# A change to a kernel

A Trainium2 kernel in raw Bass. Each change is traced through the code before it is run; then its result is given, and at the end why.

## The inputs

From the reference program:

~~~python
D_MODEL = 1024
BATCH = 1
SEQ = 512
DEPTH = 2
BRANCH_WIDTH = 512
N_BRANCH = 3
EPS = 1e-6
NEG_BIG = -1e30
HG_HEADS = 4
HG_DIM = 128
HG_CHUNK = 64
AT_HEADS = 4
AT_DIM = 128
IDX_HEADS = 8
IDX_DIM = 64
TOPK_MAX = 256
Q_BLOCK = 128
ROPE_THETA = 10000.0
S5_GROUP = 16
S5_GROUPS = BRANCH_WIDTH // S5_GROUP
S5_STATE = 64
IN_SPLITS = (
    HG_HEADS * HG_DIM, HG_HEADS * HG_DIM, HG_HEADS * HG_DIM, BRANCH_WIDTH,
    AT_HEADS * AT_DIM, AT_DIM, AT_DIM, BRANCH_WIDTH,
    IDX_HEADS * IDX_DIM, IDX_DIM, IDX_HEADS,
    BRANCH_WIDTH, BRANCH_WIDTH,
    N_BRANCH * D_MODEL,
)
N_IN = 4 * BRANCH_WIDTH + (2 * BRANCH_WIDTH + 2 * AT_DIM) + (IDX_HEADS * IDX_DIM + IDX_DIM + IDX_HEADS) + 2 * BRANCH_WIDTH + N_BRANCH * D_MODEL
kernel_name = "hybrid_hgrn2_dsa_s5_gated_trunk"
_drawn_inputs = setup_inputs
def setup_inputs(seed: int = 0) -> dict:
    key = jax.random.key(seed)
    ks = jax.random.split(key, 26)
    f32 = jnp.float32
    L, D, W, G, P = DEPTH, D_MODEL, BRANCH_WIDTH, S5_GROUPS, S5_STATE
    nrm = lambda k, shape, s: jax.random.normal(k, shape, f32) * s
    x = nrm(ks[0], (BATCH, SEQ, D), 1.0)
    c = nrm(ks[1], (BATCH, D), 1.0)
    offsets = jax.random.randint(ks[2], (BATCH, 1), 0, 1024, dtype=jnp.int32)
    positions = (offsets + jnp.arange(SEQ, dtype=jnp.int32)[None, :]).astype(jnp.int32)
    n_idx = jnp.arange(P, dtype=f32)
    return {
        "x": x,
        "c": c,
        "positions": positions,
        "ada_w": nrm(ks[3], (L, D, 3 * D), 0.5 * D ** -0.5),
        "ada_b": nrm(ks[4], (L, 3 * D), 0.02),
        "norm_g": 1.0 + nrm(ks[5], (L, D), 0.01),
        "w_in": nrm(ks[6], (L, D, N_IN), D ** -0.5),
        "hg_lb_logits": nrm(ks[7], (L, HG_HEADS * HG_DIM), 0.1),
        "hg_onorm_g": 1.0 + nrm(ks[8], (L, HG_DIM), 0.01),
        "at_qnorm_g": 1.0 + nrm(ks[9], (L, AT_DIM), 0.01),
        "at_knorm_g": 1.0 + nrm(ks[10], (L, AT_DIM), 0.01),
        "s5_a_re": -0.5 + nrm(ks[11], (L, G, P), 0.01),
        "s5_a_im": math.pi * n_idx[None, None, :] + nrm(ks[12], (L, G, P), 0.01),
        "s5_log_dt": jax.random.uniform(ks[13], (L, G), f32, math.log(1e-3), math.log(1e-1)),
        "s5_b_re": nrm(ks[14], (L, G, P, S5_GROUP), (2.0 * S5_GROUP) ** -0.5),
        "s5_b_im": nrm(ks[15], (L, G, P, S5_GROUP), (2.0 * S5_GROUP) ** -0.5),
        "s5_c_re": nrm(ks[16], (L, G, S5_GROUP, P), (2.0 * P) ** -0.5),
        "s5_c_im": nrm(ks[17], (L, G, S5_GROUP, P), (2.0 * P) ** -0.5),
        "s5_d": nrm(ks[18], (L, W), 1.0),
        "s5_glu_w": nrm(ks[19], (L, W, W), W ** -0.5),
        "s5_glu_b": nrm(ks[20], (L, W), 0.02),
        "w_branch": nrm(ks[21], (L, N_BRANCH, W, D), W ** -0.5),
        "w_out": nrm(ks[22], (L, D, D), D ** -0.5),
    }
def setup_inputs(seed=0):
    import zlib
    import numpy as np
    out = dict(_drawn_inputs(seed))
    spreads = {}
    factors = {'ada_b': 3.398,
     'norm_g': 8.0,
     'hg_lb_logits': 6.075,
     'hg_onorm_g': 8.0,
     'at_qnorm_g': 8.0,
     'at_knorm_g': 8.0,
     's5_a_re': 64.0,
     's5_a_im': 64.0,
     's5_log_dt': 64.0,
     's5_b_re': 64.0,
     's5_b_im': 64.0,
     's5_c_re': 64.0,
     's5_c_im': 64.0,
     's5_glu_w': 2.673,
     's5_glu_b': 8.0}
    for name, (base, spread) in spreads.items():
        noise = np.random.default_rng([zlib.crc32(name.encode()), seed]).standard_normal(out[name].shape)
        drawn = base * np.exp(spread * noise) if base else spread * noise
        out[name] = __import__('jax').numpy.asarray(drawn.astype(out[name].dtype))
    for name, factor in factors.items():
        out[name] = (out[name] * factor).astype(out[name].dtype)
    return out
~~~

## The kernel

This version passes the check below. Parts that the changes do not touch are left out, as marked.

~~~python
import math
from contextlib import ExitStack
import numpy as np
import concourse.bass as bass
from concourse import mybir
F32 = mybir.dt.float32
F32R = mybir.dt.float32r
I32 = mybir.dt.int32
ALU = mybir.AluOpType
ACT = mybir.ActivationFunctionType
AX = mybir.AxisListType
P = 128
DEPTH, S, D, W = 2, 512, 1024, 512
ND = D // P
NT = S // P
NW = W // P
HEADS, HD = 4, 128
IH, IDIM = 8, 64
TOPK = 128
EPS = 1e-6
NEG_BIG = -1e30
TAKEN = -3e38
LEVELS = [1, 2, 4, 8, 16, 32, 64]
G, GC, SP_ = 32, 16, 64
QG = P // GC
CH = 8
NCH = S // CH
KC, NCOL = 4, 256
CHUNK = KC * NCOL
RAW_SLOTS, SPLIT_SLOTS = 4, 3
ATT_SCALE = 1.0 / math.sqrt(HD)
MAGIC = 12582912.0
INV2PI = 0.15915494309189535
PI_A, PI_B, PI_C = 6.28125, 0.0019350051879882812, 3.0199159819567018e-07
PI_IN = 3.1415925
HALF_PI = math.pi / 2
COLS = {"hq": (0, 512), "hf": (512, 512), "hv0": (1024, 256), "hv1": (1280, 256), "hg": (1536, 512), "q": (2048, 512),
        "kv": (2560, 256), "ag": (2816, 512), "iq": (3328, 512), "ikw": (3840, 72),
        "su": (3912, 512), "sg": (4424, 512), "mg": (4936, 3072)}
IKW = 72
def schedule():
    steps = [("xT", k) for k in range(ND)]
    steps += [("ada", 0, c) for c in range(24)]
    for l in range(DEPTH):
        todo = [("ada", l + 1, c) for c in range(24)] if l + 1 < DEPTH else []
        def more(n):
            out = todo[:n]
            del todo[:n]
            return out
        def hg(p, *parts):
            return [("hg", l, p, part) for part in parts]
        def idx(b, *heads):
            return [("idx", l, b, h) for h in heads]
        def s5(j, *parts):
            return [("s5", l, j, part) for part in parts]
        steps += [("h", l)]
        steps += [("tm", l, "iq"), ("tm", l, "ikw"), ("tm", l, "kv"), ("ikT", l)]
        steps += [("iqT", l, t) for t in range(1, NT)]
        steps += [("tm", l, "q"), ("cm", l, "hf", 0), ("cm", l, "hq", 0), ("kT", l)]
        steps += hg(0, 0) + idx(3, 0, 1) + hg(0, 1) + idx(3, 2, 3) + hg(0, 2) + [("tm", l, "hv0")]
        steps += hg(0, 3) + idx(3, 4, 5) + hg(0, 4) + idx(3, 6, 7) + hg(0, 5) + [("tm", l, "hv1")]
        steps += hg(0, 6) + [("qT", l, t) for t in range(NT)] + hg(0, 7, 8, 9, 10)
        steps += [("cm", l, "hg", 0), ("cm", l, "hf", 1), ("cm", l, "hq", 1)]
        steps += hg(1, 0) + idx(2, 0, 1) + hg(1, 1) + idx(2, 2, 3, 4) + hg(1, 2) + idx(2, 5, 6, 7)
        steps += hg(1, 3) + idx(1, 0, 1, 2) + hg(1, 4) + idx(1, 3, 4, 5) + hg(1, 5) + idx(1, 6, 7)
        steps += hg(1, 6, 7, 8, 9, 10) + [("cm", l, "hg", 1)]
        mg = [[("cm", l, f"mg{n}", j) for j in range(4)] for n in range(3)]
        wb = [[("cm", l, f"wb{n}", j) for j in range(4)] for n in range(3)]
        att = lambda b, part: [("att", l, b, part)]
        steps += att(0, 0) + [("topk", l, 1), ("cm", l, "su", 0)] + att(0, 1) + [("cm", l, "su", 1), ("s5u", l)]
        steps += att(1, 0) + [("topk", l, 2), mg[0][0]] + att(1, 1) + [wb[0][0]]
        steps += att(2, 0) + [("topk", l, 3), mg[0][1]] + att(2, 1) + [wb[0][1]]
        steps += att(3, 0) + [mg[0][2]] + att(3, 1) + [wb[0][2]]
        steps += s5(0, 0) + [mg[0][3]] + s5(0, 1) + [wb[0][3], ("cm", l, "ag", 0)] + s5(0, 2) + [("cm", l, "ag", 1)]
        steps += s5(0, 3) + s5(1, 0) + [mg[1][0]] + s5(1, 1) + [wb[1][0]] + s5(1, 2) + [mg[1][1]]
        steps += s5(1, 3) + s5(2, 0) + [wb[1][1]] + s5(2, 1) + [mg[1][2]] + s5(2, 2) + [wb[1][2]]
        steps += s5(2, 3) + s5(3, 0) + [mg[1][3]] + s5(3, 1) + s5(3, 2) + [wb[1][3]] + s5(3, 3)
        steps += [("gelu", l)]
        steps += [("cm", l, "glu", p) for p in range(2)]
        steps += [("cm", l, "sg", p) for p in range(2)]
        for j in range(4):
            steps += [mg[2][j]] + more(2) + [wb[2][j]] + more(2)
        steps += [("msplit", l)]
        for j in range(4):
            steps += [("cm", l, "wo", j)] + more(2)
            if l == DEPTH - 1 and j % 2:
                steps += [("outT", j // 2, t) for t in range(NT)]
        assert not todo
    return steps
def chunks_of(step):
    kind = step[0]
    if kind == "ada":
        _, l, c = step
        return [("ada_w", l, KC * (c % 2), NCOL * (c // 2), NCOL)]
    if kind == "tm":
        _, l, name = step
        col, width = COLS[name]
        return [("w_in", l, KC * kh, col + c0, min(NCOL, width - c0))
                for c0 in range(0, width, NCOL) for kh in range(2)]
    if kind == "cm":
        _, l, name, j = step
        if name[:2] == "wb":
            return [(name, l, 0, NCOL * j, NCOL)]
        if name == "glu":
            return [("s5_glu_w", l, 0, NCOL * j, NCOL)]
        if name == "wo":
            return [("w_out", l, KC * kh, NCOL * j, NCOL) for kh in range(2)]
        col = COLS["mg"][0] + D * int(name[2]) if name[:2] == "mg" else COLS[name][0]
        return [("w_in", l, KC * kh, col + NCOL * j, NCOL) for kh in range(2)]
    return []
STEPS = schedule()
CHUNKS = [(c, step[0] == "ada") for step in STEPS for c in chunks_of(step)]
FULL = [n for n, (c, _) in enumerate(CHUNKS) if c[4] == NCOL]
NARROW = [n for n, (c, _) in enumerate(CHUNKS) if c[4] != NCOL]
def first_chunks():
    first, n = {}, 0
    for step in STEPS:
        first[step] = n
        n += len(chunks_of(step))
    return first
FIRST = first_chunks()
def done_after():
    done, n = {}, 0
    for step in STEPS:
        if step[0] != "ada":
            n += len(chunks_of(step))
        done[step] = n
    return done
DONE = done_after()
class Banks:
    def __init__(self):
        self.uses, self.full = {}, {}
        count, done = [0] * 8, [0] * 8
        pair, ring = 0, 0
        for step in STEPS:
            kind = step[0]
            if kind == "tm":
                got = [((step, t), t, True) for t in range(NT)]
            elif kind == "cm":
                got = [((step, i), 2 * pair + i, True) for i in range(2)]
                pair ^= 1
            elif kind == "ada":
                got = [(("ada", step[1]), 7, False)] if step[2] == 0 else []
            elif kind == "h":
                got = [((step, 0), 7, False)]
            elif kind == "hg":
                got = [((step[:3], n), HG_BANKS[n], False) for n in HG_PARTS[step[3]]]
            else:
                got = []
                for n in BANKS_OF[kind](step) if kind in BANKS_OF else ():
                    got.append(((step[:3] if kind in ("att", "s5") else step, n), 4 + ring, False))
                    ring = (ring + 1) % 3
            for key, bank, by_chunk in got:
# ... lines 154 to 161 left out
BANKS_OF = {
# ... lines 163 to 166 left out
HG_LEV, HG_KT, HG_O, HG_ST, HG_SS = 0, 16, 18, 20, 26
HG_BANKS = [4 + n % 3 for n in range(16)] + [5, 6] + [4, 5] + [6, 0] * 3 + [6, 0]
HG_PARTS = [(2 * n, 2 * n + 1) for n in range(8)] + [(16, 17), (18, 19, 20, 21, 22, 23, 24, 25), (26, 27)]
BANKS = Banks()
VEC_COLS = 24 + 8 + 1 + 4 + 4
V_ADAB, V_NORM, V_ONORM, V_D, V_GLUB = 0, 24, 32, 33, 37
CONST_COLS = 1164
HG0 = 11936
ARENA = HG0 + 9984 + 2048
NPOW = CH + 1
def split_of():
    out, n = {}, 0
    for i, (_, is_ada) in enumerate(CHUNKS):
        if not is_ada:
            out[i] = n
            n += 1
    return out
SPLIT_NO = split_of()
SPLIT_CHUNK = sorted(SPLIT_NO)
ADA_NO = {n: i for i, n in enumerate(n for n in range(len(CHUNKS)) if n not in SPLIT_NO)}
def program(nc, wfull, wnarrow, x, cvec, pos, lblog, vecs, gains, s5v, s5m, consts, masks, out):
    x_scratch = nc.dram_tensor("x_scratch", (DEPTH, P, ND, S), F32, kind="Internal").ap()
    u_scratch = nc.dram_tensor("u_scratch", (DEPTH, NW, P, CH, NCH), F32, kind="Internal").ap()
    y_scratch = nc.dram_tensor("y_scratch", (DEPTH, NW, P, QG, NCH), F32, kind="Internal").ap()
    with ExitStack() as ctx:
        def sb(name, shape, dt=F32):
            return ctx.enter_context(nc.sbuf_tensor(name, shape, dt))
        def sem(name):
            return ctx.enter_context(nc.semaphore(name))
# ... lines 196 to 206 left out
        prod = sb("prod", [P, 2, S])
# ... lines 208 to 218 left out
        ada = sb("ada", [P, 2, NCOL])
# ... lines 220 to 222 left out
        def region(at, *shape):
            size = int(np.prod(shape))
            view = arena[:, at:at + size]
            if len(shape) > 1:
                names = "abcd"[:len(shape)]
                view = view.rearrange(f"p ({' '.join(names)}) -> p {' '.join(names)}",
                                      **dict(zip(names[1:], shape[1:])))
            return view
# ... lines 231 to 261 left out
        y_g = region(HG0 + 6144, NW, S)
# ... lines 263 to 285 left out
        bank = [ctx.enter_context(nc.psum_tensor(f"bank{n}", [P, S], F32)) for n in range(8)]
# ... lines 287 to 292 left out
        chunk_done = sem("chunk_done")
# ... lines 294 to 312 left out
        merged, m_hi_done, m_done = sem("merged"), sem("m_hi_done"), sem("m_done")
# ... lines 314 to 321 left out
        gl_sq, gl_arg, gl_sig, gl_split, gl_hi = (
            sem("gl_sq"), sem("gl_arg"), sem("gl_sig"), sem("gl_split"), sem("gl_hi"))
        glu_sig = sem("glu_sig")
        def wait_free(e, key):
            b, u = BANKS.uses[key]
            if u:
                e.wait_ge(bank_read[b], u)
            return bank[b]
        def wait_full(e, key):
            b, _ = BANKS.uses[key]
            where, value = BANKS.full[key]
            e.wait_ge(chunk_done if where == "chunk" else bank_full[where], value)
            return bank[b]
        def wait_read(e, key):
            b, u = BANKS.uses[key]
            e.wait_ge(bank_read[b], u + 1)
        def full(key):
            return bank_full[BANKS.uses[key][0]]
        def read(key):
            return bank_read[BANKS.uses[key][0]]
        block = ctx.enter_context(nc.Block())
        def wait_x(e, l, k):
            wait_read(e, (("xT", k), 0) if l == 0 else (("cm", l - 1, "wo", k // 2), k % 2))
        def gate_no(l, branch, i):
            return 12 * l + 4 * branch + i
        def sig_no(l, what, i):
            at = {"hg": 0, "mg0": 4, "ag": 12, "mg1": 16, "sg": 24, "mg2": 28}
            return 36 * l + at[what] + i
        def idx_no(l, b, h):
            return IH * (3 * l + 3 - b) + h
        def d_no(l, p, n):
            return 16 * (2 * l + p) + n
        def e_no(l, p, n):
            return 18 * (2 * l + p) + n
        def mrg_no(l, branch, k):
            return 2 * ND * l + ND * (branch - 1) + k
        SIGS = []
        for l in range(DEPTH):
            for name in ("hg", "mg0", "ag", "mg1", "sg", "mg2"):
                for j in range(2 if name[0] != "m" else 4):
                    SIGS += [(("cm", l, name if name[0] != "m" else "wb" + name[2], j), i) for i in range(2)]
        def y_unused(e, l, what):
            last = {"hg": ("cm", l - 1, "wb2", 3), "ag": ("cm", l, "wb0", 3), "gelu": ("cm", l, "wb1", 3),
                    "sg": ("cm", l, "glu", 1)}[what]
            if last in FIRST:
                e.wait_ge(chunk_done, DONE[last])
        ISC = {1: 0, 2: 256, 3: 640}
        ATT_LAST = [("att", l, NT - 1) for l in range(DEPTH)]
        @block.sync
        def _(sp):
            for a, b in ((cst, consts), (msk, masks), (vec, vecs), (gq, gains), (s5p, s5v), (posi, pos),
                         (lbt[:, 0:DEPTH], lblog), (cs[:, 0], cvec)):
                sp.dma_start(a[:] if not isinstance(a, bass.AP) else a, b).then_inc(const_in, 16)
            for t in range(NT):
                sp.dma_start(x_tm[:, t], x[t * P:(t + 1) * P, :]).then_inc(x_in, 16)
# ... lines 377 to 379 left out
            for step in STEPS:
# ... lines 381 to 395 left out
                def y_back(j):
                    wait_read(sp, (("s5", l, j), 6))
                    sp.dma_start(y_scratch[l, j], tt).then_inc(y_saved, 16)
                    sp.wait_ge(y_saved, 16 * (NW * l + j + 1))
                    for gg in range(QG):
                        sp.dma_start(y_cm[gg * GC:(gg + 1) * GC, j].rearrange("p (j n) -> p j n", j=CH),
                                     y_scratch[l, j, :, gg, :].rearrange("(j c) n -> c j n", j=CH)
                                     ).then_inc(ycm_in, 16)
# ... lines 404 to 412 left out
                if kind == "s5" and step[3] == 1:
# ... lines 414 to 416 left out
                    else:
                        wait_read(sp, (("s5", l, j - 1), 6))
                    for jj in range(CH):
                        sp.dma_start(u_j[jj * GC:(jj + 1) * GC], u_scratch[l, j, :, jj, :].rearrange(
                            "(g c) n -> c g n", g=QG)).then_inc(u_in, 16)
                    if j:
                        y_back(j - 1)
                if kind == "s5" and step[3] == 2:
                    j, key = step[2], step[:3]
                    wait_read(sp, (key, 0))
                    wait_read(sp, (key, 1))
                    sp.wait_ge(mt_clear, l + 1)
                    for jj in range(CH):
                        sp.dma_start(mt[jj * GC:(jj + 1) * GC, :, jj * GC:P],
                                     kt[0:GC, :, 0:(CH - jj) * GC]).then_inc(mt_in, 16)
                if kind == "gelu":
                    y_back(NW - 1)
                if kind == "cm" and step[2] == "glu" and step[3] == 1:
                    sp.wait_ge(ycm_in, 16 * QG * NW * (l + 1))
                    sp.dma_start(x_back, x_scratch[l]).then_inc(x_back_in, 16)
# ... lines 437 to 441 left out
            sp.wait_ge(out_saved, 16 * 2 * NT)
            sp.wait_ge(x_saved, 16 * DEPTH)
            sp.wait_ge(y_saved, 16 * NW * DEPTH)
        @block.gpsimd
        def _(pool):
            lo_no = [0]
            def low_parts(upto):
                while lo_no[0] < len(SPLIT_CHUNK) and SPLIT_CHUNK[lo_no[0]] < upto:
                    m = lo_no[0]
                    n = SPLIT_CHUNK[m]
                    width = CHUNKS[n][0][4]
                    pool.wait_ge(hi_done, m + 1)
                    hi, lo = w_hi[:, m % SPLIT_SLOTS, :, 0:width], w_lo[:, m % SPLIT_SLOTS, :, 0:width]
                    nc.gpsimd.tensor_tensor(lo, raw[:, n % RAW_SLOTS, :, 0:width], hi.bitcast(F32),
                                            ALU.subtract).then_inc(lo_done, 1)
                    lo_no[0] += 1
            for step in STEPS:
                kind, l = step[0], step[1]
                low_parts(FIRST[step] + len(chunks_of(step)) + 2)
                if kind == "s5" and step[3] == 0:
                    j = step[2]
                    gs = slice(QG * j, QG * (j + 1))
                    shape = [P, QG, CH, GC]
                    re, im = (pw[:, i, CH - 1::-1, gs].rearrange("p m g -> p g m").unsqueeze(3).broadcast_to(shape)
                              for i in range(2))
                    wv = wmat.rearrange("p g (j c) -> p g j c", j=CH)
                    pool.wait_ge(s5_small, NW * l + j + 1)
                    nc.gpsimd.tensor_tensor(wv, re, bbs[:, 0].unsqueeze(2).broadcast_to(shape), ALU.mult)
                    nc.gpsimd.tensor_tensor(wtp, im, bbs[:, 1].unsqueeze(2).broadcast_to(shape), ALU.mult
                                            ).then_inc(pool_step, 1)
                    pool.wait_ge(pool_step, NW * l + j + 1)
                    nc.gpsimd.tensor_tensor(wv, wv, wtp, ALU.add).then_inc(s5_pool, 1)
        @block.scalar
        def _(act):
            steps = [0]
            def then_wait(ins):
                steps[0] += 1
                ins.then_inc(act_step, 1)
                act.wait_ge(act_step, steps[0])
            hi = [0]
            def high_parts(upto):
                while hi[0] < len(SPLIT_CHUNK) and SPLIT_CHUNK[hi[0]] < upto:
                    m = hi[0]
                    n = SPLIT_CHUNK[m]
                    width = CHUNKS[n][0][4]
                    act.wait_ge(raw_full[n % RAW_SLOTS], 16 * (n // RAW_SLOTS + 1))
                    if m >= SPLIT_SLOTS:
                        act.wait_ge(chunk_done, m - SPLIT_SLOTS + 1)
                    nc.scalar.activation(w_hi[:, m % SPLIT_SLOTS, :, 0:width],
                                         raw[:, n % RAW_SLOTS, :, 0:width], ACT.Copy).then_inc(hi_done, 1)
                    hi[0] += 1
            act.wait_ge(const_in, 16 * 8)
            nc.scalar.activation(cs[:, 1], cs[:, 0], ACT.Sigmoid).then_inc(cs_sig, 1)
            act.wait_ge(ang_ready, 1)
            nc.scalar.activation(sin_t[:], sin_t[:], ACT.Sin).then_inc(rope_tab, 1)
            then_wait(nc.scalar.activation(cos_t[:], cos_t[:], ACT.Sin, scale=-1.0, bias=half_pi))
            act.wait_ge(lb_exp, 1)
            nc.scalar.activation(lbt[:, 2:2 + DEPTH], lbt[:, 2:2 + DEPTH], ACT.Exp).then_inc(rope_tab, 1)
            for step in STEPS:
                kind, l = step[0], step[1]
                high_parts(FIRST[step] + len(chunks_of(step)) + 2)
                if kind == "xT":
                    src = wait_full(act, (step, 0))
                    nc.scalar.activation(xm[:, step[1]], src[:], ACT.Copy).then_inc(read((step, 0)), 1)
                if kind == "h":
                    for k in range(ND):
                        wait_x(act, l, k)
                        if k >= 2:
                            act.wait_ge(sq_used, (ND - 1) * l + k - 1)
                        nc.scalar.activation(sq[:, k % 2], xm[:, k], ACT.Square).then_inc(sq_ready, 1)
                    src = wait_full(act, (step, 0))
                    nc.scalar.activation(rb, src[:], ACT.Ln, scale=1.0 / D, bias=eps).then_inc(read((step, 0)), 1)
                    wait_read(act, (step, 0))
                    nc.scalar.activation(rb, rb, ACT.Exp, scale=-0.5).then_inc(r_ready, 1)
                    if l:
                        act.wait_ge(chunk_done, DONE[step])
                    for k in range(ND):
                        act.wait_ge(t_ready, ND * l + k + 1)
                        nc.scalar.activation(h_hi[:, k], ht[:, k % 4], ACT.Identity,
                                             bias=mod[:, l, k:k + 1]).then_inc(hhi_done, 1)
# ... lines 522 to 585 left out
                if kind == "hg":
# ... lines 587 to 605 left out
                    if part == 9:
                        for i in range(2):
                            src = wait_full(act, (key, HG_O + i))
                            nc.scalar.activation(hk[:, i], src[:], ACT.Square).then_inc(hsq_ready, 1)
                    if part == 10:
                        for i in range(2):
# ... lines 612 to 616 left out
                if kind == "cm" and step[2] in ("hg", "ag", "sg", "mg0", "mg1", "mg2"):
# ... lines 618 to 625 left out
                    if name[0] != "m":
                        branch = {"hg": 0, "ag": 1, "sg": 2}[name]
                        for i in range(2):
                            n = gate_no(l, branch, 2 * j + i)
                            act.wait_ge(prod_ready, n + 1)
                            if i == 0 and j == 0:
                                y_unused(act, l, name)
                            nc.scalar.activation(y_hi[:, 2 * j + i], prod[:, n % 2], ACT.Copy).then_inc(y_hi_done, 1)
                if kind == "cm" and step[2] == "su":
                    for i in range(2):
# ... lines 636 to 641 left out
                if kind == "s5u":
                    wait_read(act, (("cm", l, "su", 1), 1))
                    act.dma_start(u_scratch[l].rearrange("q p j n -> p q (j n)"), up).then_inc(u_saved, 16)
                if kind == "s5":
                    j, part, key = step[2], step[3], step[:3]
                    if part == 0:
# ... lines 648 to 658 left out
                    if part == 1:
                        for q in range(2):
                            src = wait_full(act, (key, q))
                            if q == 0 and (l or j):
                                act.wait_ge(mt_in, 16 * CH * (NW * l + j))
                            nc.scalar.activation(kt[0:GC, 4 * q:4 * q + 4],
                                                 src[0:GC].rearrange("p (a b) -> p a b", a=4),
                                                 ACT.Copy).then_inc(read((key, q)), 1)
                        for q in range(2):
                            src = wait_full(act, (key, 2 + q))[:].rearrange("p (a b) -> p a b", a=4)
                            gs = slice(4 * q, 4 * q + 4)
                            nc.scalar.activation(wt1[:, gs], src, ACT.Copy)
                            nc.scalar.activation(wt2[:, gs, 0:SP_], src[:, :, SP_:P], ACT.Copy)
                            nc.scalar.activation(wt2[:, gs, SP_:P], src[:, :, 0:SP_], ACT.Copy, scale=-1.0
                                                 ).then_inc(read((key, 2 + q)), 1)
                    if part == 3:
                        src = wait_full(act, (key, 6))
                        nc.scalar.activation(tt, src[:].rearrange("p (g n) -> p g n", g=QG), ACT.Copy
                                             ).then_inc(read((key, 6)), 1)
                if kind == "gelu":
                    for k in range(NW):
                        act.wait_ge(gl_sq, NW * l + k + 1)
                        if k == 0:
                            y_unused(act, l, "gelu")
                        nc.scalar.activation(prod[:, k % 2], y_g[:, k], ACT.Square).then_inc(gl_arg, 1)
                        act.wait_ge(gl_sig, NW * l + k + 1)
                        nc.scalar.activation(prod[:, k % 2], prod[:, k % 2], ACT.Sigmoid,
                                             scale=2 * math.sqrt(2 / math.pi)).then_inc(gl_arg, 1)
                        act.wait_ge(gl_split, NW * l + k + 1)
                        nc.scalar.activation(y_hi[:, k], y_g[:, k], ACT.Copy).then_inc(gl_hi, 1)
                if kind == "cm" and step[2] == "glu":
                    for i in range(2):
                        k = 2 * step[3] + i
                        src = wait_full(act, (step, i))
                        if k >= 2:
                            act.wait_ge(glu_used, NW * l + k - 1)
                        nc.scalar.activation(prod[:, k % 2], src[:], ACT.Sigmoid,
                                             bias=vec[:, l, V_GLUB + k:V_GLUB + k + 1]).then_inc(read((step, i)), 1)
                if kind == "msplit":
                    for k in range(ND):
                        if k == 0:
                            act.wait_ge(chunk_done, DONE[("cm", l, "mg2", 3)])
                        act.wait_ge(merged, mrg_no(l, 2, k) + 1)
                        nc.scalar.activation(h_hi[:, k], xm[:, k], ACT.Copy).then_inc(m_hi_done, 1)
                if kind == "outT":
                    half, t = step[1], step[2]
                    src = wait_full(act, (step, 0))
                    nc.scalar.activation(o_tm[:, t, half * S:(half + 1) * S], src[:], ACT.Copy).then_inc(read((step, 0)), 1)
        @block.vector
        def _(dve):
            steps = [0]
            v = nc.vector
            def mark(ins):
                steps[0] += 1
                ins.then_inc(dve_step, 1)
                return steps[0]
            def after(n):
                dve.wait_ge(dve_step, n)
            def then_wait(ins):
                after(mark(ins))
            def reduce_angle(x_, t_):
                then_wait(v.tensor_scalar(t_, x_, INV2PI, MAGIC, ALU.mult, ALU.add))
                then_wait(v.tensor_scalar(t_, t_, MAGIC, None, ALU.subtract))
                for part in (PI_A, PI_B, PI_C):
                    then_wait(v.scalar_tensor_tensor(x_, t_, -part, x_, ALU.mult, ALU.add))
                then_wait(v.tensor_scalar(x_, x_, PI_IN, -PI_IN, ALU.min, ALU.max))
            def rotate(x1, x2, cos_, sin_, shape):
                size = int(np.prod(shape))
                names = "abcd"[:len(shape)]
                ta, tb = (rope[:, i, 0:size].rearrange(f"p ({' '.join(names)}) -> p {' '.join(names)}",
                                                       **dict(zip(names[1:], shape[1:]))) for i in range(2))
# ... lines 730 to 742 left out
            reduce_angle(sin_t[:], cos_t[:])
            v.scalar_tensor_tensor(cos_t[:], sin_t[:], -1.0, sin_t[:], ALU.mult, ALU.max).then_inc(ang_ready, 1)
            then_wait(v.tensor_tensor(lbt[:, 4], lbt[:, 0], lbt[:, 1], ALU.max))
            v.tensor_tensor(lbt[:, 2:4], lbt[:, 0:2], lbt[:, 4:5].broadcast_to([P, 2, NW]), ALU.subtract
                            ).then_inc(lb_exp, 1)
# ... lines 748 to 757 left out
            def s5_layer(l):
# ... lines 759 to 772 left out
                mark(v.tensor_copy(s5s[:, 6], ang[:, CH]))
                v.scalar_tensor_tensor(ab, ang, -1.0, ang, ALU.mult, ALU.max).then_inc(s5_ang, 1)
                dve.wait_ge(s5_trig, l + 1)
                mark(v.tensor_copy(s5s[:, 5], lnm[:, CH]))
# ... lines 777 to 793 left out
            def s5_quarter(l, j, step):
# ... lines 795 to 798 left out
                else:
                    wait_full(dve, (("s5", l, j - 1), 6))
                    dve.wait_ge(s5_pool, NW * l + j)
                b3 = [P, QG, GC]
# ... lines 803 to 814 left out
                def combine(out_, re, im, x_, y_, op, n):
                    shape = [P, QG, n, GC]
                    re, im = (a.rearrange("p m g -> p g m").unsqueeze(3).broadcast_to(shape) for a in (re, im))
                    x_, y_ = (a.unsqueeze(2).broadcast_to(shape) for a in (x_, y_))
                    t_ = wtmp[:, :, 0:n]
                    mark(v.tensor_tensor(out_, re, x_, ALU.mult))
                    then_wait(v.tensor_tensor(t_, im, y_, ALU.mult))
                    then_wait(v.tensor_tensor(out_, out_, t_, op))
# ... lines 823 to 827 left out
                reduce_angle(tang, tcos)
                v.scalar_tensor_tensor(tcos, tang, -1.0, tang, ALU.mult, ALU.max).then_inc(s5_tab_ang, 1)
            def s5_states(l, j, step):
                dve.wait_ge(s5_tab, NW * l + j + 1)
# ... lines 832 to 844 left out
            for step in STEPS:
# ... lines 846 to 866 left out
                if kind == "ada" and step[2] == 23:
                    src = wait_full(dve, ("ada", l))
                    v.tensor_tensor(mod[:, l], src[:, 0:24], vec[:, l, V_ADAB:V_ADAB + 24], ALU.add
                                    ).then_inc(read(("ada", l)), 1)
                    wait_read(dve, ("ada", l))
                    v.scalar_tensor_tensor(mod[:, l, 8:16], mod[:, l, 8:16], 1.0, vec[:, l, V_NORM:V_NORM + 8],
                                           ALU.add, ALU.mult).then_inc(mod_ready, 1)
                if kind == "h":
                    dve.wait_ge(r_ready, l + 1)
                    dve.wait_ge(mod_ready, l + 1)
                    def low(k):
                        dve.wait_ge(hhi_done, ND * l + k + 1)
                        v.scalar_tensor_tensor(h_lo[:, k], ht[:, k % 4], mod[:, l, k:k + 1],
                                               h_hi[:, k].bitcast(F32), ALU.add, ALU.subtract).then_inc(h_ready, 1)
                    for k in range(ND):
                        if k >= 4:
                            dve.wait_ge(h_ready, ND * l + k - 3)
                        v.scalar_tensor_tensor(ht[:, k % 4], xm[:, k], mod[:, l, 8 + k:9 + k], rb, ALU.mult, ALU.mult
                                               ).then_inc(t_ready, 1)
# ... lines 886 to 962 left out
                if kind == "topk":
# ... lines 964 to 969 left out
                    dve.wait_ge(rl_used, idx_no(l, b, IH - 1) + 1)
                    then_wait(v.tensor_tensor(diag, diag, cmin, ALU.min))
                    for r in range(TOPK // 8):
                        then_wait(v.max(top, wk if r else acc))
                        then_wait(v.match_replace(wk, top, wk if r else acc, TAKEN))
                    then_wait(v.tensor_scalar(acc, wk, -2e38, NEG_BIG, ALU.is_gt, ALU.mult))
                    v.tensor_tensor(diag, diag, cneg, ALU.min).then_inc(mask_ready, 1)
                if kind == "att" and step[3] == 0:
                    b = step[2]
# ... lines 979 to 988 left out
                    for h in range(HEADS):
                        wait_read(dve, (step, h))
                    then_wait(v.tensor_reduce(stat[:, 24:28], logit[:, :, 0:keys], AX.X, ALU.max))
                    v.tensor_scalar(stat[:, 32:36], stat[:, 24:28], -1.0, None, ALU.mult).then_inc(neg_ready, 1)
                    dve.wait_ge(exp_ready, HEADS * (NT * l + b + 1))
# ... lines 994 to 997 left out
                if name == "hf":
                    p = step[3]
                    for i in range(2):
# ... lines 1001 to 1004 left out
                        then_wait(v.tensor_scalar(hk[:, i], lf[:, i], -1.0, 1.0, ALU.mult, ALU.add))
                        v.tensor_scalar(lf[:, i], lf[:, i], 1e-30, None, ALU.max).then_inc(hf_ready, 1)
                    for i in range(2):
                        n = 4 * l + 2 * p + i
# ... lines 1009 to 1016 left out
                    def difference(n):
                        m, i = LEVELS[n // 2], n % 2
                        if n >= 2:
                            dve.wait_ge(qk_ready, e_no(l, p, n - 2) + 1)
                        elif p:
                            dve.wait_ge(hr_ready, 2 * (2 * l + p))
                        dve.wait_ge(b_ready, 4 * l + 2 * p + i + 1)
                        view = lf[:, i].rearrange("p (n m) -> p n m", m=2 * m)
                        v.tensor_tensor(dd[:, i].rearrange("p (n m) -> p n m", m=2 * m), view,
                                        view[:, :, m - 1:m].broadcast_to([P, S // (2 * m), 2 * m]), ALU.subtract
                                        ).then_inc(d_ready, 1)
                    def products(n):
                        m, i = LEVELS[n // 2], n % 2
                        dve.wait_ge(e_ready, e_no(l, p, n) + 1)
                        wait_read(dve, (("cm", l, "hq", p), i))
                        kv_, qv_, ev_, k_, q_ = (a.rearrange("p (n m) -> p n m", m=2 * m) for a in
                                                 (kp[:, n // 2 % 2 * 2 + i], qp[:, n // 2 % 2 * 2 + i], dd[:, i], hk[:, i], hq[:, i]))
                        v.tensor_tensor(kv_[:, :, 0:m], k_[:, :, 0:m], ev_[:, :, 0:m], ALU.mult)
                        v.tensor_tensor(qv_[:, :, m:2 * m], q_[:, :, m:2 * m], ev_[:, :, m:2 * m], ALU.mult
                                        ).then_inc(qk_ready, 1)
                    def level(n):
                        m, i = n // 2, n % 2
                        src = wait_full(dve, (key, 2 + n))
                        wait_read(dve, (key, n))
                        v.copy_predicated(sct[:, i].rearrange("p (c t) -> p c t", c=NT),
                                          msk[:, m].bitcast(I32).unsqueeze(1).broadcast_to([P, NT, P]),
                                          src[:].rearrange("p (c t) -> p c t", c=NT)).then_inc(read((key, 2 + n)), 1)
# ... lines 1044 to 1093 left out
                if kind == "cm" and name in ("hg", "ag", "sg"):
                    j = step[3]
                    branch = {"hg": 0, "ag": 1, "sg": 2}[name]
                    for i in range(2):
# ... lines 1098 to 1113 left out
                        else:
                            dve.wait_ge(glu_used, NW * l + k + 1)
                            pre = y_g[:, k]
                        v.tensor_tensor(prod[:, n % 2], prod[:, n % 2], pre, ALU.mult).then_inc(prod_ready, 1)
                        if k == 0:
                            y_unused(dve, l, name)
                        dve.wait_ge(y_hi_done, n + 1)
                        v.tensor_tensor(y_lo[:, k], prod[:, n % 2], y_hi[:, k].bitcast(F32), ALU.subtract
                                        ).then_inc(y_done, 1)
                if kind == "cm" and name[:2] == "wb":
                    branch, j = int(name[2]), step[3]
                    for i in range(2):
                        k = 2 * j + i
                        wait_read(dve, (("cm", l, f"mg{branch}", j), i))
                        src = wait_full(dve, (step, i))
                        sg_ = sig[:, sig_no(l, f"mg{branch}", k) % 2]
                        if branch == 0:
                            if k == 0:
# ... lines 1132 to 1136 left out
                        if k >= 2:
                            dve.wait_ge(merged, mrg_no(l, branch, k - 2) + 1)
                        v.tensor_tensor(prod[:, k % 2], src[:], sg_, ALU.mult).then_inc(read((step, i)), 1)
                        wait_read(dve, (step, i))
                        v.tensor_tensor(xm[:, k], xm[:, k], prod[:, k % 2], ALU.add).then_inc(merged, 1)
                if kind == "s5":
                    j, part = step[2], step[3]
                    if part == 0:
                        if j == 0:
                            s5_layer(l)
                        s5_quarter(l, j, step[:3])
                    if part == 2:
                        s5_states(l, j, step[:3])
                if kind == "gelu":
                    for k in range(NW):
                        n = NW * l + k
                        dve.wait_ge(ycm_in, 16 * QG * (n + 1))
                        v.scalar_tensor_tensor(y_g[:, k].rearrange("p (n j) -> p j n", j=CH),
                                               up[:, k].rearrange("p (j n) -> p j n", j=CH),
                                               vec[:, l, V_D + k:V_D + k + 1],
                                               y_cm[:, k].rearrange("p (j n) -> p j n", j=CH), ALU.mult, ALU.add
                                               ).then_inc(gl_sq, 1)
                    for k in range(NW):
                        n = NW * l + k
                        dve.wait_ge(gl_arg, 2 * n + 1)
                        then_wait(v.tensor_scalar(prod[:, k % 2], prod[:, k % 2], 0.044715, 1.0, ALU.mult, ALU.add))
                        v.tensor_tensor(prod[:, k % 2], prod[:, k % 2], y_g[:, k], ALU.mult).then_inc(gl_sig, 1)
                        dve.wait_ge(gl_arg, 2 * n + 2)
                        v.tensor_tensor(y_g[:, k], y_g[:, k], prod[:, k % 2], ALU.mult).then_inc(gl_split, 1)
                        dve.wait_ge(gl_hi, n + 1)
                        v.tensor_tensor(y_lo[:, k], y_g[:, k], y_hi[:, k].bitcast(F32), ALU.subtract
                                        ).then_inc(gl_lo, 1)
                if name == "glu":
                    for i in range(2):
                        k = 2 * step[3] + i
                        wait_read(dve, (step, i))
                        v.tensor_tensor(y_g[:, k], y_g[:, k], prod[:, k % 2], ALU.mult).then_inc(glu_used, 1)
                if kind == "msplit":
                    for k in range(ND):
                        dve.wait_ge(m_hi_done, ND * l + k + 1)
                        v.tensor_tensor(h_lo[:, k], xm[:, k], h_hi[:, k].bitcast(F32), ALU.subtract
                                        ).then_inc(m_done, 1)
                if name == "wo":
                    for i in range(2):
                        k = 2 * step[3] + i
                        src = wait_full(dve, (step, i))
                        dve.wait_ge(x_back_in, 16 * (l + 1))
                        v.scalar_tensor_tensor(xm[:, k], src[:], mod[:, l, 16 + k:17 + k], x_back[:, k],
                                               ALU.mult, ALU.add).then_inc(read((step, i)), 1)
        @block.tensor
        def _(pe):
            mm = nc.tensor.matmul
            def three(out_, a_hi, a_lo, b_hi, b_lo, first, last):
                mm(out_, a_hi, b_hi, start=first, stop=False)
                mm(out_, a_hi, b_lo, start=False, stop=False)
                return mm(out_, a_lo, b_hi, start=False, stop=last)
            def split_chunk(n):
                m = SPLIT_NO[n]
                pe.wait_ge(lo_done, m + 1)
                return w_hi[:, m % SPLIT_SLOTS], w_lo[:, m % SPLIT_SLOTS]
            pe.wait_ge(const_in, 16 * 8)
            for step in STEPS:
                kind, l = step[0], step[1]
                if kind == "xT":
                    k = step[1]
                    if k == 0:
                        pe.wait_ge(x_in, 16 * NT)
                    dst = wait_free(pe, (step, 0))
                    for t in range(NT):
                        last = nc.tensor.transpose(dst[:, t * P:(t + 1) * P], x_tm[:, t, k * P:(k + 1) * P], ident)
                    last.then_inc(full((step, 0)), 1)
                if kind == "ada" and step[2] % 2:
                    c = step[2]
                    if c == 1:
                        wait_free(pe, ("ada", l))
                    pe.wait_ge(ada_used, 24 * l + c + 1)
                    for ct in range(2):
                        last = mm(bank[7][:, c - 1 + ct:c + ct], ada[:, c // 2 % 2, ct * P:(ct + 1) * P],
                                  ones[:, 0:1], start=True, stop=True)
                    last.then_inc(full(("ada", l)) if c == 23 else ada_mm, 1)
                if kind == "h":
                    dst = wait_free(pe, (step, 0))
                    for k in range(ND):
                        pe.wait_ge(sq_ready, ND * l + k + 1)
                        last = mm(dst[:], ones, sq[:, k % 2], start=k == 0, stop=k == ND - 1)
                        if k < ND - 1:
                            last.then_inc(sq_used, 1)
                    last.then_inc(full((step, 0)), 1)
                if kind == "tm":
                    n = FIRST[step]
                    for c0 in range(0, COLS[step[2]][1], NCOL):
                        for kh in range(2):
                            wh, wl = split_chunk(n)
                            width = CHUNKS[n][0][4]
                            pe.wait_ge(h_ready, ND * l + KC * kh + KC)
                            for t in range(NT):
                                dst = bank[t]
                                if c0 == 0 and kh == 0:
                                    wait_free(pe, (step, t))
                                for kk in range(KC):
# ... lines 1237 to 1243 left out
                if kind == "cm":
# ... lines 1245 to 1251 left out
                    for kh in range(halves):
                        wh, wl = split_chunk(n + kh)
                        for ct in range(2):
                            dst = wait_free(pe, (step, ct)) if kh == 0 else bank[BANKS.uses[(step, ct)][0]]
                            for kk in range(KC):
                                k = KC * kh + kk
                                if name == "wo":
                                    pe.wait_ge(m_done, ND * l + k + 1)
                                x_hi, x_lo = (y_hi, y_lo) if halves == 1 else (h_hi, h_lo)
                                cols = slice(ct * P, (ct + 1) * P)
# ... lines 1262 to 1413 left out
_OUT = (1, S, D)
def laid_out(inputs):
    a = {k: np.asarray(v) for k, v in inputs.items()}
    wb = a["w_branch"]
    source = {"ada_w": a["ada_w"], "w_in": a["w_in"], "wb0": wb[:, 0], "wb1": wb[:, 1], "wb2": wb[:, 2],
              "s5_glu_w": a["s5_glu_w"], "w_out": a["w_out"]}
    def chunk(n):
        (name, l, k0, c0, width), _ = CHUNKS[n]
        w = source[name][l, k0 * P:(k0 + KC) * P, c0:c0 + width]
        return w.reshape(KC, P, width).transpose(1, 0, 2)
    wfull = np.stack([chunk(n) for n in FULL])
    wnarrow = np.stack([chunk(n) for n in NARROW])
    def cm(v):
        v = v.reshape(*v.shape[:-1], -1, P)
        return np.moveaxis(v, -1, 0)
# ... lines 1429 to 1459 left out
def kernel(**inputs):
# ... lines 1461 to 1464 left out
    for name, value in laid_out(inputs).items():
        value = np.ascontiguousarray(value)
        arrays[f"in_{name}"] = value
        args.append(nc.dram_tensor(f"in_{name}", value.shape, mybir.dt.from_np(value.dtype),
                                   kind="ExternalInput").ap())
    out = nc.dram_tensor("out", (S, D), F32, kind="ExternalOutput").ap()
# ... lines 1471 to 1474 left out
~~~

## The check

Each version is built for the chip and then run in the instruction-level simulator with its race detector on. The run must end, and the outputs must be finite and agree with the reference within bounds. A version can fail by a data race, a semaphore race, a deadlock, NaN or inf, wrong values, a read of memory that it has not written, or a refusal by the build. The simulator fills memory that was never written with NaN and refuses most reads of bytes that still belong to an earlier tile.

## Change 1, to the kernel above

~~~diff
--- before.py
+++ after.py
@@ -74,10 +74,12 @@
         steps += s5(0, 0) + [mg[0][3]] + s5(0, 1) + [wb[0][3], ("cm", l, "ag", 0)] + s5(0, 2) + [("cm", l, "ag", 1)]
         steps += s5(0, 3) + s5(1, 0) + [mg[1][0]] + s5(1, 1) + [wb[1][0]] + s5(1, 2) + [mg[1][1]]
         steps += s5(1, 3) + s5(2, 0) + [wb[1][1]] + s5(2, 1) + [mg[1][2]] + s5(2, 2) + [wb[1][2]]
-        steps += s5(2, 3) + s5(3, 0) + [mg[1][3]] + s5(3, 1) + s5(3, 2) + [wb[1][3]] + s5(3, 3)
+        steps += s5(2, 3) + s5(3, 0) + s5(3, 1) + s5(3, 2) + s5(3, 3)
         steps += [("gelu", l)]
+        steps += [mg[1][3], wb[1][3]]
         steps += [("cm", l, "glu", p) for p in range(2)]
-        steps += [("cm", l, "sg", p) for p in range(2)]
+        for p in range(2):
+            steps += [("cm", l, "sg", p)] + more(2)
         for j in range(4):
             steps += [mg[2][j]] + more(2) + [wb[2][j]] + more(2)
         steps += [("msplit", l)]
@@ -109,6 +111,16 @@
         return [("w_in", l, KC * kh, col + NCOL * j, NCOL) for kh in range(2)]
     return []
 STEPS = schedule()
+def tensor_order():
+    order, owed = [], []
+    for step in STEPS:
+        if step[0] == "ada" and step[1]:
+            owed.append(step)
+        else:
+            order += [step] + owed
+            owed = []
+    assert not owed
+    return order
 CHUNKS = [(c, step[0] == "ada") for step in STEPS for c in chunks_of(step)]
 FULL = [n for n, (c, _) in enumerate(CHUNKS) if c[4] == NCOL]
 NARROW = [n for n, (c, _) in enumerate(CHUNKS) if c[4] != NCOL]
@@ -457,7 +469,7 @@
                     lo_no[0] += 1
             for step in STEPS:
                 kind, l = step[0], step[1]
-                low_parts(FIRST[step] + len(chunks_of(step)) + 2)
+                low_parts(FIRST[step] + len(chunks_of(step)) + (3 if kind == "gelu" else 2))
                 if kind == "s5" and step[3] == 0:
                     j = step[2]
                     gs = slice(QG * j, QG * (j + 1))
@@ -499,7 +511,7 @@
             nc.scalar.activation(lbt[:, 2:2 + DEPTH], lbt[:, 2:2 + DEPTH], ACT.Exp).then_inc(rope_tab, 1)
             for step in STEPS:
                 kind, l = step[0], step[1]
-                high_parts(FIRST[step] + len(chunks_of(step)) + 2)
+                high_parts(FIRST[step] + len(chunks_of(step)) + (3 if kind == "gelu" else 2))
                 if kind == "xT":
                     src = wait_full(act, (step, 0))
                     nc.scalar.activation(xm[:, step[1]], src[:], ACT.Copy).then_inc(read((step, 0)), 1)
@@ -676,15 +688,19 @@
                         nc.scalar.activation(tt, src[:].rearrange("p (g n) -> p g n", g=QG), ACT.Copy
                                              ).then_inc(read((key, 6)), 1)
                 if kind == "gelu":
+                    def square(k):
+                        act.wait_ge(gl_sq, NW * l + k + 1)
+                        nc.scalar.activation(prod[:, k % 2], y_g[:, k], ACT.Square).then_inc(gl_arg, 1)
+                    square(0)
                     for k in range(NW):
-                        act.wait_ge(gl_sq, NW * l + k + 1)
-                        if k == 0:
-                            y_unused(act, l, "gelu")
-                        nc.scalar.activation(prod[:, k % 2], y_g[:, k], ACT.Square).then_inc(gl_arg, 1)
+                        if k < NW - 1:
+                            square(k + 1)
                         act.wait_ge(gl_sig, NW * l + k + 1)
                         nc.scalar.activation(prod[:, k % 2], prod[:, k % 2], ACT.Sigmoid,
                                              scale=2 * math.sqrt(2 / math.pi)).then_inc(gl_arg, 1)
                         act.wait_ge(gl_split, NW * l + k + 1)
+                        if k == 0:
+                            y_unused(act, l, "gelu")
                         nc.scalar.activation(y_hi[:, k], y_g[:, k], ACT.Copy).then_inc(gl_hi, 1)
                 if kind == "cm" and step[2] == "glu":
                     for i in range(2):
@@ -1156,14 +1172,17 @@
                                                vec[:, l, V_D + k:V_D + k + 1],
                                                y_cm[:, k].rearrange("p (j n) -> p j n", j=CH), ALU.mult, ALU.add
                                                ).then_inc(gl_sq, 1)
-                    for k in range(NW):
-                        n = NW * l + k
-                        dve.wait_ge(gl_arg, 2 * n + 1)
+                    def cubic(k):
+                        dve.wait_ge(gl_arg, 2 * NW * l + max(1, 2 * k))
                         then_wait(v.tensor_scalar(prod[:, k % 2], prod[:, k % 2], 0.044715, 1.0, ALU.mult, ALU.add))
                         v.tensor_tensor(prod[:, k % 2], prod[:, k % 2], y_g[:, k], ALU.mult).then_inc(gl_sig, 1)
-                        dve.wait_ge(gl_arg, 2 * n + 2)
+                    cubic(0)
+                    for k in range(NW):
+                        if k < NW - 1:
+                            cubic(k + 1)
+                        dve.wait_ge(gl_arg, 2 * NW * l + min(2 * k + 3, 2 * NW))
                         v.tensor_tensor(y_g[:, k], y_g[:, k], prod[:, k % 2], ALU.mult).then_inc(gl_split, 1)
-                        dve.wait_ge(gl_hi, n + 1)
+                        dve.wait_ge(gl_hi, NW * l + k + 1)
                         v.tensor_tensor(y_lo[:, k], y_g[:, k], y_hi[:, k].bitcast(F32), ALU.subtract
                                         ).then_inc(gl_lo, 1)
                 if name == "glu":
@@ -1195,7 +1214,7 @@
                 pe.wait_ge(lo_done, m + 1)
                 return w_hi[:, m % SPLIT_SLOTS], w_lo[:, m % SPLIT_SLOTS]
             pe.wait_ge(const_in, 16 * 8)
-            for step in STEPS:
+            for step in tensor_order():
                 kind, l = step[0], step[1]
                 if kind == "xT":
                     k = step[1]
~~~

### Trace

1. Hunks in order.
 - `schedule()`: `mg[1][3]` and `wb[1][3]` move from inside the s5(3,·) steps to just after `("gelu", l)`. Two `ada` steps follow each `sg` step. This moves chunk numbers, `BANKS` keys, `DONE`, and the users of `prod`, `sig`, `xm`.
 - `tensor_order()`: TensorE takes next-layer `ada` steps one non-ada step later (bank 7, `ada_mm`).
 - GpSimd and ScalarE lookahead at gelu: 3 chunks, not 2 (`w_lo`, `w_hi`, `lo_done`, `hi_done`).
 - ScalarE gelu: `square(k+1)` is issued ahead of sigmoid k; `y_unused` moves to before the first `y_hi` copy (`prod`, `gl_arg`).
 - VectorE gelu: `cubic(k+1)` is issued ahead; new `gl_arg` wait values.
 - TensorE loops over `tensor_order()`.

2. `gl_arg` counts, l=0. ScalarE increments: square0=1, square1=2, sigmoid0=3, square2=4, sigmoid1=5, square3=6, sigmoid2=7, sigmoid3=8. `max(1, 2 * k)` gives cubic waits 1, 2, 4, 6, which are exactly the squares. `min(2 * k + 3, 2 * NW)` gives 3, 5, 7, 8, exactly the sigmoids. For l=1 the base is 8 on both sides. One engine increments the semaphore, so no count can be met by another increment out of order.

3. Does the pipelining overwrite a `prod` slot within gelu? square2 writes slot 0 at trip k=1, after trip 0 waited `gl_split` ≥ 1, the increment of VectorE's last read of slot 0. square3 writes slot 1 after `gl_split` ≥ 2. Sigmoid k waits `gl_sig` ≥ k+1. cubic(1) works in slot 1 while sigmoid0 works in slot 0. `y_g[:, k]` reads in cubic follow `gl_sq` through square k. Slots hold.

4. Can gelu deadlock? VectorE: cubic0, cubic1 (needs 2), multiply0 (needs 3), `gl_hi` ≥ 1, y_lo0, cubic2 (needs 4). ScalarE: square0, square1, sigmoid0 (`gl_sig` 1), `gl_split` 1, then `y_unused`, copy0, square2. Each wait refers to something issued earlier on the other engine. At k=3 no further square or cubic is issued. The only outside wait is `y_unused`.

5. `y_unused(act, l, "gelu")` waits `chunk_done` ≥ `DONE[("cm", l, "wb1", 3)]`, a step now after gelu. Can TensorE reach it while ScalarE sits in gelu? With n = `FIRST[gelu]`, chunks n and n+1 are mg1/3 and n+2 is wb1/3. Lookahead 3 makes ScalarE and GpSimd split all three before that wait. For n+2 the `w_hi` slot needs the chunk three split chunks earlier, which is wb1/2, already issued on TensorE. The bank pairs alternate, so mg1/3 takes mg1/2's pair and wb1/3 takes wb1/2's; their reads (sigmoid on ScalarE, product on VectorE) are issued before gelu. wb1/3 does not need the mg1/3 sigmoid. The loader's lines 381 to 395 are left out; in the printed part sync waits at gelu for bank use 6 of s5(3), read before ScalarE enters gelu. No cycle appears.

6. Does gelu overwrite `y_hi` or `y_lo` while wb1/3 reads them? `y_hi` copy 0 follows `y_unused`; `y_lo` follows `gl_hi`, which follows that copy. Closed by those waits, for later k by queue order on ScalarE plus the already satisfied wait.

7. `ada` counts: 4 after sg, 16 in the mg2 loop, and the wo loop takes 4 more in wo0 and wo1, for 24; `assert not todo` holds. The last owed pair follows wo1, and wo2 carries it, so `assert not owed` holds. TensorE runs sg0, sg1, ada0, ada1, mg2/0, ada2, ada3. Step ada4 on VectorE reuses the first `ada` slot, and TensorE runs ada1 before mg2/0, so its matmuls are reachable. At ada23 VectorE waits on bank 7, which TensorE fills after wo2; wo2's banks are wo0's, read earlier by VectorE. `DONE` omits ada, and non-ada order is unchanged. VectorE's own `ada` waits lie in lines left out.

8. `sig` slots: `SIGS` keeps mg1 before sg, matching the new order. `merged` counts keep the order k=0..7 per branch, with wb1 still before wb2.

9. The moved wb1/3 uses `prod` after gelu. Entry: `v.tensor_tensor(prod[:, k % 2], src[:], sg_, ALU.mult)` with k=6, 7 writes slots 0 and 1. Gelu's last uses of both slots precede `gl_hi` ≥ 4, on which VectorE waited. Entry is safe.

10. Exit: who writes `prod` next? glu follows. ScalarE issues `nc.scalar.activation(prod[:, k % 2], src[:], ACT.Sigmoid, ...)` for k=0 and 1. Its guard is `if k >= 2: act.wait_ge(glu_used, ...)`, so for k=0, 1 the only wait is `wait_full(act, (step, i))`, a `chunk_done` value. Before the change the last VectorE use of `prod` there was gelu's multiply, ordered by ScalarE's own `gl_split` waits. Now VectorE's wb1/3 stands between: it writes `prod[:, 0]` and then reads it in `v.tensor_tensor(xm[:, k], xm[:, k], prod[:, k % 2], ALU.add).then_inc(merged, 1)`, likewise slot 1.

11. Does glu/0's `chunk_done` imply that VectorE finished wb1/3? Pairs: mg1/3 = A, wb1/3 = B, glu/0 = A, glu/1 = B. So `wait_free` for glu/0 waits on mg1/3's reads, made by ScalarE, not on wb1/3's. Only glu/1 waits on pair B, and that wait is on the products' increments, which do not cover the add for k=7. The glu/0 operands are gelu's `y_hi`, `y_lo`, and VectorE makes the last `y_lo` before it starts wb1/3. Weight splits at that step reach glu0, glu1 and the first sg0 chunk; their slots wait on mg1/3 and wb1/3 being finished by TensorE, again not by VectorE.

12. Could ScalarE's mg1/3 step order it? Its slot waits are in lines 618 to 625, left out; reuse of `sig` needs k=4, 5 readers from wb1/2, since k=6 and 7 fill the two slots. A wait there on wb1/3 would be circular, as wb1/3 needs those sigmoids. TensorE's lines 1245 to 1251 for glu are also left out and unchanged; what glu's operands require is `gl_lo`, incremented before wb1/3. No printed wait orders `merged` with glu's sigmoid.

13. The Trainium skill's architecture page says engines run in parallel and synchronize only through semaphores. VectorE's write and read of `prod[:, 0:2]` in wb1/3 and ScalarE's glu k=0, 1 writes are therefore unordered in both layers. In time VectorE probably finishes first behind glu's matmuls, so values may be right, but a race detector needs order.

14. Weighing: the gelu pipeline, the moved `y_unused` and the delayed ada steps close. The `prod` conflict between wb1/3 and glu/0 stands on every schedule and should be met first, in layer 0. The remaining doubt is a hidden TensorE wait. The forecast is a data race.

Verdict before the run: it fails with a data race (chance of passing: 13 in 100).

### Result

The version failed with a data race.

~~~text
RaceCondition: Single-core race (core 0)
WRITE(prod) without proper synchronization with prior op READ(prod) which is DVE instruction #740, but this WRITE is only synchronized with DVE instructions through #738.
Prior Instruction I-4686 : DVE TensorTensor wait:S[bank2_read]>=19 out=[dt.float32@xm_set+3072:[[4096, 128], [1, 512]]] in=[dt.float32@xm_set+3072:[[4096, 128], [1, 512]], dt.float32@prod_set:[[1024, 128], [1, 512]]] op=AluOpType.add  update:S[merged]++1
Current Instruction I-1984 : ACT Activation wait:S[chunk_done]>=61 out=[dt.float32@prod_set:[[1024, 128], [1, 512]]] in=[dt.float32@bank0_set:[[512, 128], [1, 512]], dt.float32@vec_set+37:[[82, 128], [1, 1]], 1, 0] func=ActivationFunctionType.Sigmoid  update:S[bank0_read]++1
~~~

## Trying a fix

Steps 10 to 13 found this. The ACT Sigmoid writing `prod` at offset 0, with bias `vec_set+37`, is glu k=0; DVE #740, writing `xm_set+3072`, is wb1/3's add for k=6. The repair must order both unguarded slots, so k=0 and k=1 need `merged` waits.

~~~diff
--- before.py
+++ after.py
@@ -709,4 +709,6 @@
                         if k >= 2:
                             act.wait_ge(glu_used, NW * l + k - 1)
+                        else:
+                            act.wait_ge(merged, mrg_no(l, 1, ND - 2 + k) + 1)
                         nc.scalar.activation(prod[:, k % 2], src[:], ACT.Sigmoid,
                                              bias=vec[:, l, V_GLUB + k:V_GLUB + k + 1]).then_inc(read((step, i)), 1)
~~~

The waits are 7 and 8 in layer 0, 23 and 24 in layer 1: the adds of wb1/3 that read slots 0 and 1. Those adds need only mg1/3's sigmoids and wb1/3's matmuls, all reachable before glu, so no cycle appears. Later `merged` increments come from the same engine and are ordered after the counted ones. The remaining risk is a second fault in the moved steps or delayed ada work whose waits lie in omitted lines. Chance of passing: 84 in 100.

The patched version passed the check.

The run confirms that the two `merged` waits close the fault and leave no cycle; no chip ran the patched version. The waits cover exactly the two unguarded slots. They hold glu's sigmoid 0 until wb1/3's add for k=6 and sigmoid 1 until the add for k=7, and keep all of the change. The forecast's "need only mg1/3's sigmoids and wb1/3's matmuls" is false: the adds also follow gelu in VectorE's queue, and both products wait on earlier `merged` counts.

## Why change 1 failed

A scratch slot may be overwritten from another engine only after a wait that covers its last reader, directly or through a chain of other waits. The Trainium skill's architecture page says engines run in parallel and synchronize only through semaphores, so nothing else protects the bytes on a chip. Before the change, ScalarE's own `gl_split` waits covered gelu, the last user before glu. Whether the sigmoid, behind glu's matmuls, ever overtakes the add there is not run.

The trace in hindsight. The forecast was right. Steps 9 to 13 decided it and hold: the moved wb1/3 as a new `prod` user, the missing wait for k=0 and 1, and bank pairs that do not link glu/0 to wb1/3. One sentence of step 4 is false: `y_unused` is not the only outside wait, because VectorE's gelu also waits `ycm_in` for sync's loads, as it did before the change. Step 5 likewise passes over sync's `y_saved` wait on its own store at gelu. Neither changes the verdict. Step 5 (loader), step 7 (VectorE's `ada` waits) and step 12 (TensorE's glu lines, ScalarE's gate lines) rested on left-out lines; the failing run settles step 12's doubt for k=6, since no hidden wait covered its add. The patched version's pass also settles the deadlock questions of steps 4, 5 and 7 in the simulator.

To carry over. When a step that uses a shared scratch buffer is moved between two other users, check the next writer on another engine: a guard that skips the first trips (`if k >= 2`) may have relied on the previous user's own waits.
